# Two transformer layers with mLSTM, attention, SSD, pooling and product-key experts

A Trainium2 kernel in raw Bass, and a series of changes to it. Each change is traced through the code, then its result is given.

SP streams 436 weight units into a four-slot ring `raw` and modulation blocks into a four-slot `ada_ring`; ACT and GpSimd split each unit into two halves of high and low parts for TensorE. TensorE fills two rings of four PSUM banks: ACT mostly empties `psA` and DVE `psD`, with `a_ready`/`a_drained` and `d_ready`/`d_drained` counting fills and frees. DVE also reduces the modulation blocks in `ada_block`, normalises, adds residuals and picks the top experts. In the expert stage `U`, a view of `arena`, holds 128 rows: 64 take Gelu results early, and 64 start as ones that collect the gates and are multiplied by late Gelu results. Semaphores written by hand order everything across engines, and `own` makes an engine wait for its own instruction.

## The inputs

The reference program's inputs, by name, type and shape:

~~~text
x: float32 [1, 256, 1024]
c: float32 [1, 1024]
positions: int32 [1, 256]
ada_w: float32 [1, 1024, 6144]
ada_b: float32 [1, 6144]
norm1_g: float32 [1, 1024]
norm2_g: float32 [1, 1024]
normf_g: float32 [1024]
w_in: float32 [1, 1024, 5640]
b_in: float32 [1, 5640]
conv_w: float32 [1, 4, 1024]
conv_b: float32 [1, 1024]
m_norm_g: float32 [1, 512]
p_mlstm: float32 [1, 512, 1024]
p_moba: float32 [1, 512, 1024]
w_out: float32 [1, 1024, 1024]
w_gate: float32 [1, 1024, 2816]
w_up: float32 [1, 1024, 2816]
w_down: float32 [1, 2816, 1024]
c_2: float32 [1, 1024]
w_ada_2: float32 [1, 1024, 6144]
b_ada_2: float32 [1, 6144]
norm_mix_2: float32 [1, 1024]
norm_ffn_2: float32 [1, 1024]
w_in_2: float32 [1, 1024, 3088]
pool_w_2: float32 [1, 4, 128, 128]
pool_b_2: float32 [1, 4, 128]
pool_scale_2: float32 [1, 4, 128]
conv_w_2: float32 [1, 4, 1536]
conv_b_2: float32 [1, 1536]
dt_bias_2: float32 [1, 16]
a_log_2: float32 [1, 16]
d_skip_2: float32 [1, 16]
ssd_norm_2: float32 [1, 1024]
w_out_2: float32 [1, 1536, 1024]
w_query_2: float32 [1, 1024, 2048]
sub_keys1_2: float32 [1, 8, 128, 128]
sub_keys2_2: float32 [1, 8, 128, 128]
expert_down_2: float32 [1, 16384, 1024]
expert_up_2: float32 [1, 16384, 1024]
norm_final_2: float32 [1024]
~~~

## The kernel

This version passes the check below. Parts that the changes do not touch are left out, as marked.

~~~python
from contextlib import ExitStack, contextmanager
import concourse.bass as bass
from concourse import mybir
F32 = mybir.dt.float32
F32R = mybir.dt.float32r
I32 = mybir.dt.int32
U32 = mybir.dt.uint32
ALU = mybir.AluOpType
ACT = mybir.ActivationFunctionType
AX = mybir.AxisListType
P = 128
T = 256
NT = T // P
D = 1024
KC = D // P
MH, MD = 4, 128
AH, AD = 8, 64
FF = 2816
FC = FF // P
CONV = 4
SH, SP = 16, 64
SG = 2
POOLS = (2, 4, 8, 16)
NPOOL = len(POOLS)
XBC = 12
MIXC = NPOOL + KC
Z2_Z, Z2_POOL = XBC, XBC + KC
QH, NK, TOPK = 8, 128, 16
EPS = 1e-6
FAR = -1e30
LOWEST = -3.0e38
LATE = 64
EARLY = LATE - 16
MAGIC = 12582912.0
TWO_PI = (6.28125, 0.0019350051879882812, 3.0199157663446432e-07)
PI_BELOW = 3.1415925
Z_MQ, Z_MK, Z_MO, Z_GA, Z_GB, Z_N = 0, 4, 8, 12, 20, 28
TOK_BLOCKS = 4
COLS = {}
# ... lines 40 to 46 left out
NCOLS = sum(w for _, w in COLS.values())
STREAM = (("gates", 1), ("tok", 16), ("feat", 28), ("proj", 8), ("wout", 8), ("gateup", 44), ("down", 22),
          ("dt", 1), ("win2", 24), ("wout2", 12), ("query", 16), ("expert_down", 128), ("expert_up", 128))
UNITS = sum(n for _, n in STREAM)
SLOTS = 4
HALF = 512
RING_A = (("ssq1", 1), ("mixers", 48), ("ssq2", 1), ("gate", 22),
          ("ssqf", 1), ("ssq_mix", 1), ("win2", 20), ("ssd_decay", 20), ("ssq_ssd", 1), ("ssq_ffn", 1), ("query", 16),
          ("experts", 128), ("expert_up", 4), ("ssq_final", 1))
RING_D = (("gates", 1), ("tok", 8), ("gate_cols", 1), ("attn_scores", 8), ("m_decay", 4), ("m_scores", 4),
# ... lines 57 to 59 left out
BANKS = 4
def starts(stages):
    at, n = {}, 0
    for name, count in stages:
        at[name] = n
        n += count
    return at
A_AT, D_AT = starts(RING_A), starts(RING_D)
BESIDE_Z = {8: ("qkT", 0), 9: ("qkT", 2), 10: ("qkT", 4), 11: ("qkT", 6), 17: ("probsT", 0), 18: ("probsT", 2),
            19: ("probsT", 4), 20: ("probsT", 6), 21: ("attn", 0), 22: ("attn", 2)}
MIXER_BANKS = {}
# ... lines 71 to 75 left out
def decay_bank(h):
    return A_AT["ssd_decay"] + h + min(h // 2 + 1, NPOOL)
def pool_bank(g):
    return A_AT["ssd_decay"] + 3 * g
class Count:
    def __init__(self):
        self.n = 0
        self.loop = None
    def value(self, back=0):
        return self.n - back if self.loop is None else self.loop + (self.n - back)
@contextmanager
def repeat(eng, times, per):
    before = {c: c.n for c in per}
    with eng.Fori(0, times) as i:
        for c, k in per.items():
            c.loop = i * k
        yield i
    for c, k in per.items():
        assert c.n - before[c] == k, (c.n - before[c], k)
        c.loop, c.n = None, before[c] + k * times
class Own:
    def __init__(self, eng, sem):
        self.eng, self.sem, self.count = eng, sem, Count()
    def __call__(self, ins):
        ins.then_inc(self.sem, 1)
        self.count.n += 1
        self.eng.wait_ge(self.sem, self.count.value())
class Fill:
    def __init__(self, pe, psum, ready, drained):
        self.pe, self.psum, self.ready, self.drained, self.count = pe, psum, ready, drained, Count()
    def bank(self):
        n = self.count.n
        self.count.n += 1
        assert n >= BANKS or self.count.loop is None
        if n >= BANKS:
            self.pe.wait_ge(self.drained, self.count.value(BANKS))
        return self.psum[:, n % BANKS, :]
    def full(self, ins):
        ins.then_inc(self.ready, 1)
class Empty:
    def __init__(self, eng, psum, ready, drained):
        self.eng, self.psum, self.ready, self.drained, self.count = eng, psum, ready, drained, Count()
    def bank(self):
        n = self.count.n
        self.count.n += 1
        self.eng.wait_ge(self.ready, self.count.value())
        return self.psum[:, n % BANKS, :]
    def free(self, ins, settle=False):
        ins.then_inc(self.drained, 1)
        if settle:
            self.eng.wait_ge(self.drained, self.count.value())
def two_mixers_program(nc, x, c, c_2, pos, cols_in, bias_tok, pool_w, keys, ada, ada2, gates, tok, feat, proj,
                       wout, gateup, down, dt, win2, wout2, query, expert_down, expert_up, out):
    with ExitStack() as ctx:
        def sb(name, shape, dt=F32):
            return ctx.enter_context(nc.sbuf_tensor(name, shape, dt))
        sems = {}
        def sem(name):
            if name not in sems:
                sems[name] = ctx.enter_context(nc.semaphore(name))
            return sems[name]
        psA = ctx.enter_context(nc.psum_tensor("psA", [P, BANKS, 512], F32))
        psD = ctx.enter_context(nc.psum_tensor("psD", [P, BANKS, 512], F32))
        MAP = 4096 + 2048 + 2048 + 2048 + 2048 + 4096 + 32768
        sb("map", [P, MAP])
        map_at = nc.sbuf_base - 4 * MAP
        def at_place(name, at, n, dt=F32):
            return nc.alloc_sbuf_tensor_at(name, [P, n], dt, offset=map_at + 4 * at)
        RAW, HI, LO, X_AT, M_AT, H_AT, ARENA = 0, 4096, 6144, 8192, 10240, 12288, 16384
# ... lines 145 to 181 left out
        ADA_SLOTS = 4
# ... lines 183 to 197 left out
        TOKS_AT = ADA_SLOTS * D + 2 * D + 2048 + Z_N * T
        def split_in(name, at, n):
            return [at_place(name + k, ARENA + at + i * n * T, n * T, F32R)[:, :].rearrange("p (k t) -> p k t", t=T)
                    for i, k in enumerate(("_hi", "_lo"))]
        yaT = part(arena, TOKS_AT, 4, T)
        ymT = part(arena, TOKS_AT + 1024, MH, T)
        PROBS_AT = TOKS_AT + 2048 + 1024 + NT * MH * (MD + 1) + 2048 + 2048 + 2048
# ... lines 205 to 207 left out
        F_AT = ADA_SLOTS * D + 2 * D + 2048
# ... lines 209 to 231 left out
        PADDED = T + 16
# ... lines 233 to 242 left out
        U = arena[:, :].rearrange("p (e t) -> p e t", t=T)
        def row(i):
            return late[:, i * T:(i + 1) * T]
# ... lines 246 to 277 left out
        ONEHOTS = 4
        hot = part(spare, 0, ONEHOTS, 2, NK)
        def col(name, j=0, n=1, parts=P):
            a, w = COLS[name]
            assert j + n <= w
            return cols[0:parts, a + j:a + j + n]
        def sel(h, heads):
            return ident[0:heads, h:h + 1].broadcast_to([heads, P])
# ... lines 286 to 292 left out
        def _(sp):
            sp.dma_start(cols[:, :], cols_in[:, :]).then_inc(sem("cols_in"), 16)
            sp.dma_start(c_row[:, 0, :], c.broadcast_to([P, D])).then_inc(sem("c_in"), 16)
            units, adas = Count(), Count()
            def load(src):
                n = units.n
                units.n += 1
                if n >= SLOTS:
                    v = 2 * (n - SLOTS) + 2
                    sp.wait_ge(lo_ready, v if units.loop is None else units.loop * 2 + v)
                sp.dma_start(raw[:, n % SLOTS * 1024:(n % SLOTS + 1) * 1024], src).then_inc(raw_full[n % SLOTS], 16)
            def load_ada(src):
                n = adas.n
                adas.n += 1
                if n >= ADA_SLOTS:
                    sp.wait_ge(ada_used, adas.value(ADA_SLOTS))
                sp.dma_start(ada_ring[:, n % ADA_SLOTS, :], src).then_inc(ada_full[n % ADA_SLOTS], 16)
            def stream(src, n, beside=None):
                turns, rest = divmod(n, 4)
                with repeat(sp, turns, {units: 4, adas: 4} if beside else {units: 4}) as i:
                    for j in range(4):
                        load(src(i * 4 + j))
                        if beside:
                            load_ada(beside(i * 4 + j))
                for j in range(turns * 4, n):
                    load(src(j))
            for j in range(ADA_SLOTS):
                load_ada(ada[j])
            sp.dma_start(xT[:, :, :], x[:, :, :]).then_inc(sem("x_in"), 16)
            load(gates[0])
            with repeat(sp, 3, {adas: 4}) as i:
                for j in range(4):
                    load_ada(ada[i * 4 + (j + 4)])
            for j in range(3):
                load(tok[j])
            sp.dma_start(pos_i[:, :], pos[:, :]).then_inc(sem("pos_in"), 16)
            sp.dma_start(b_tok, bias_tok.rearrange("a b -> () (a b)").broadcast_to([P, 2048]).rearrange(
                "p (a b) -> p a b", a=TOK_BLOCKS)).then_inc(sem("b_tok_in"), 16)
            sp.dma_start(c_row[:, 1, :], c_2.broadcast_to([P, D])).then_inc(sem("c_in"), 16)
            load(tok[3])
            stream(lambda u: tok[u + 4], 12, lambda u: ada[u + 16])
            stream(lambda u: feat[u], 8, lambda u: ada[u + 28])
            stream(lambda u: feat[u + 8], 20)
            stream(lambda u: proj[u], 8, lambda u: ada[u + 36])
            stream(lambda u: wout[u], 4, lambda u: ada[u + 44])
            stream(lambda u: wout[u + 4], 4)
            stream(lambda u: gateup[u], 44, lambda u: ada2[u])
            for j in range(44, 48):
                load_ada(ada2[j])
            stream(lambda u: down[u], 22)
            load(dt[0])
            stream(lambda u: win2[u], 24)
            sp.wait_ge(d_drained, D_AT["down"] + 4)
            sp.dma_start(pool_wt, pool_w[:, :, :]).then_inc(sem("pool_w_in"), 16)
            sp.dma_start(keysT, keys[:, :, :]).then_inc(sem("keys_in"), 16)
            stream(lambda u: wout2[u], 12)
            stream(lambda u: query[u], 16)
            stream(lambda u: expert_down[u], 128)
            stream(lambda u: expert_up[:, u, :], 128)
            sp.wait_ge(sem("y_ready"), KC)
            sp.dma_start(out[:, :, :], mT[:, :, :]).then_inc(sem("out_stored"), 16)
            sp.wait_ge(sem("out_stored"), 16)
        @block.gpsimd
        def _(pool):
# ... lines 357 to 364 left out
            own(nc.gpsimd.affine_select(out=mask_st[:, 0:P], in_=mask_st[:, 0:P], compare_op=ALU.is_ge, fill=FAR,
                                        base=0, pattern=[[1, P]], channel_multiplier=-1))
            nc.gpsimd.memset(ones[:, :], 1.0).then_inc(sem("consts"), 1)
            halves = Count()
            with repeat(pool, UNITS // 4, {halves: 8}):
# ... lines 370 to 378 left out
        def _(act):
            A = Empty(act, psA, a_ready, a_drained)
            own = Own(act, sem("act_own"))
            def silu_c(k):
                act.wait_ge(sem("c_in"), 16 * (k + 1))
                nc.scalar.activation(c_row[:, k, :], c_row[:, k, :], ACT.Silu).then_inc(sem("c_act"), 1)
            silu_c(0)
            halves = Count()
            def next_stage():
                next_stage.n += 1
# ... lines 389 to 399 left out
            def split(n_units=1):
                for _ in range(2 * n_units):
                    split_half()
# ... lines 403 to 409 left out
            def norm_modulated(sq, shifts, ready):
                root(xT[:, :, :], sq, D, ready)
                for j in range(KC):
                    norm_modulated.n += 1
                    act.wait_ge(sem("xn_ready"), norm_modulated.n)
                    nc.scalar.activation(h_hi[:, j, :], sq[:, j, :], ACT.Identity, bias=shifts[:, j:j + 1],
                                         scale=1.0).then_inc(sem("h_hi"), 1)
# ... lines 417 to 446 left out
            def m_silu(first):
                for j in range(first, first + 4):
                    act.wait_ge(sem("conv_ready"), j + 1)
                    nc.scalar.activation(convT[:, j, :], convT[:, j, :], ACT.Silu,
                                         bias=col("conv_b", j)).then_inc(sem("m_qk"), 1)
            def softmax_exp(first):
                act.wait_ge(sem("nmx"), first // 4 + 1)
# ... lines 454 to 465 left out
            def z_sigmoid(a, b):
                act.wait_ge(a_drained, MIXER_BANKS["z", b - 1] + 1)
                nc.scalar.activation(zT[:, a:b, :], zT[:, a:b, :], ACT.Sigmoid).then_inc(sem("sig_ready"), 1)
            def m_root():
                act.wait_ge(sem("m_ms"), 1)
                nc.scalar.activation(m_stat[:, 3, :], m_stat[:, 2, :], ACT.Sqrt, bias=eps[:, 0:1],
                                     scale=1.0 / MD).then_inc(sem("m_rms"), 1)
            def upper_y(j):
                nc.scalar.copy(y_hi[:, j, :], ymT[:, j, :] if j < MH else yaT[:, j - MH, :]).then_inc(sem("y_hi"), 1)
            beside = {10: lambda: m_silu(0), 11: lambda: m_silu(4), 12: lambda: softmax_exp(0),
                      13: lambda: softmax_exp(2), 14: lambda: softmax_exp(4), 15: lambda: softmax_exp(6),
                      16: lambda: m_decay_exp(0), 17: lambda: m_decay_exp(2), 19: lambda: z_sigmoid(Z_MO, 14),
                      20: lambda: z_sigmoid(14, 20), 23: m_root, 25: lambda: z_sigmoid(20, 25)}
            for u in range(8, Z_N):
# ... lines 480 to 494 left out
                if u == 24:
                    act.wait_ge(a_drained, MIXER_BANKS["attn", 3] + 1)
                    for j in range(4):
                        upper_y(MH + j)
# ... lines 499 to 504 left out
            def upper_m(j):
                act.wait_ge(sem("merged"), j + 1)
                nc.scalar.copy(h_hi[:, j, :], mT[:, j, :]).then_inc(sem("m_hi"), 1)
            for j in range(KC):
                split(1)
# ... lines 510 to 515 left out
            def f_upper(j):
                act.wait_ge(d_drained, j + (D_AT["up"] + 1))
                nc.scalar.copy(f_hi[:, j, :], fT[:, j, :]).then_inc(sem("f_hi"), 1)
            def gate(j):
                split(2)
                A.free(nc.scalar.activation(fT[:, j, :], A.bank()[:, 0:T], ACT.Silu))
# ... lines 522 to 538 left out
            next_stage()
            nc.scalar.activation(a_col[0:SH, 0:1], col("a_log", parts=SH), ACT.Exp).then_inc(sem("a_exp"), 1)
            log1p_exp(1)
            with repeat(act, XBC // 4, {A.count: 4, halves: 8}) as i:
# ... lines 543 to 545 left out
            def xbc_silu(j):
                act.wait_ge(sem("conv2_ready"), j + 1)
                nc.scalar.activation(xbcT[:, j, :], xbcT[:, j, :], ACT.Silu,
                                     bias=col("conv_b2", j)).then_inc(sem("xbc"), 1)
            for j in range(KC):
                if j < KC - 1:
# ... lines 552 to 571 left out
            for j in range(MIXC):
                if j < NPOOL:
                    act.wait_ge(d_drained, D_AT["pool"] + j + 1)
                else:
                    act.wait_ge(sem("ssd_normed"), j - NPOOL + 1)
                nc.scalar.copy(mix_hi[:, j, :], mixT[:, j, :]).then_inc(sem("mix_hi"), 1)
            next_stage()
            split(12)
            norm_modulated(xn2, mods[:, 1, 3 * KC:4 * KC], lambda k: (d_drained, D_AT["wout2"] + k + 1))
            next_stage()
            for j in range(2 * QH):
                split(1)
                b = A.bank()
                if j >= 4:
                    act.wait_ge(d_ready, D_AT["scores"] + j - 4 + 1)
                A.free(nc.scalar.copy(xn2[:, j % 4, :], b[:, 0:T]))
            act.wait_ge(d_drained, D_AT["scores"] + 2 * QH)
            next_stage()
            def activate(dst):
                split(1)
                A.free(nc.scalar.activation(dst, A.bank()[:, 0:T], ACT.Gelu))
            with repeat(act, EARLY // 4, {A.count: 4, halves: 8}) as i:
                for j in range(4):
                    activate(U[:, i * 4 + j, :])
                    nc.scalar.copy(U[:, i * 4 + (j + P - LATE), :], ones[:, :].unsqueeze(1).broadcast_to([P, 2, P]))
            with repeat(act, (P - LATE - EARLY) // 4 - 1, {A.count: 4, halves: 8}) as i:
                for j in range(4):
                    activate(U[:, i * 4 + (j + EARLY), :])
            act.wait_ge(sem("gate_args"), 1)
            nc.scalar.activation(picked[:, 2, :], picked[:, 2, :], ACT.Exp).then_inc(sem("gate_exp"), 1)
            nc.scalar.copy(U[:, P - LATE + EARLY:P, :].rearrange("p e t -> p (e t)").rearrange(
                "p (n k) -> p n k", k=P), ones[:, :].unsqueeze(1).broadcast_to([P, 2 * (LATE - EARLY), P])).then_inc(
                sem("ones_set"), 1)
            for j in range(4):
                activate(U[:, P - LATE - 4 + j, :])
            late_n = Count()
            act.wait_ge(d_drained, D_AT["picksT"] + 3)
            def activate_late():
                split(1)
                n = late_n.n
                late_n.n += 1
                if n >= 4:
                    act.wait_ge(sem("late_used"), late_n.value(4))
                A.free(nc.scalar.activation(late_act[:, n % 4, :], A.bank()[:, 0:T], ACT.Gelu))
            for j in range(4):
                activate_late()
            with repeat(act, LATE // 4 - 1, {A.count: 4, halves: 8, late_n: 4}):
                for j in range(4):
                    activate_late()
            def u_upper(j, slot):
                nc.scalar.copy(u_hi[:, slot, :], U[:, j, :]).then_inc(sem("u_hi"), 1)
            def next_expert(j, slot):
                split(1)
                u_upper(j, slot)
            next_stage()
            act.wait_ge(d_drained, D_AT["spread"] + T)
            act.wait_ge(sem("late_used"), LATE)
            u_upper(0, 0)
            u_upper(1, 1)
# ... lines 631 to 638 left out
        def _(dve):
            Dr = Empty(dve, psD, d_ready, d_drained)
            own = Own(dve, sem("dve_own"))
            V = nc.vector
# ... lines 643 to 646 left out
            ada_n = Count()
            def ada_block(which, j):
                n = ada_n.n
                ada_n.n += 1
                s = n % ADA_SLOTS
                at = 16 * (n // ADA_SLOTS + 1)
                dve.wait_ge(ada_full[s], at if ada_n.loop is None else ada_n.loop * 4 + at)
                V.scalar_tensor_tensor(out=ada_ring[:, s, :], in0=ada_ring[:, s, :], scalar=1.0,
                                       in1=c_row[:, which, :], op0=ALU.mult, op1=ALU.mult,
                                       accum_out=mods[:, which, bass.ds(j, 1)]).then_inc(ada_used, 1)
            def ada_bias(which, lo, hi, bias):
                dve.wait_ge(ada_used, 48 * which + hi * KC)
                own(V.tensor_tensor(mods[:, which, lo * KC:hi * KC], mods[:, which, lo * KC:hi * KC],
                                    col(bias, lo * KC, (hi - lo) * KC), ALU.add))
            def gains(which, k, vec, name):
                own(V.scalar_tensor_tensor(out=scale_cols[:, k, :], in0=mods[:, which, vec * KC:(vec + 1) * KC],
                                           scalar=1.0, in1=col(name, 0, KC), op0=ALU.add, op1=ALU.mult))
            def inverse_root(name):
                dve.wait_ge(a_drained, A_AT[name] + 1)
                own(V.reciprocal(rinv[:, :], rms[:, :]))
            def scaled(dst, src, gain, signal):
                for j in range(KC):
                    V.scalar_tensor_tensor(out=dst[:, j, :], in0=src[:, j, :], scalar=gain[:, j:j + 1],
                                           in1=rinv[:, :], op0=ALU.mult, op1=ALU.mult).then_inc(sem(signal), 1)
            def norm_modulated(name, xn_, gain, shift):
                if name != "ssq1":
                    inverse_root(name)
                for j in range(KC + 1):
                    if j < KC:
                        V.scalar_tensor_tensor(out=xn_[:, j, :], in0=xT[:, j, :], scalar=gain[:, j:j + 1],
                                               in1=rinv[:, :], op0=ALU.mult,
                                               op1=ALU.mult).then_inc(sem("xn_ready"), 1)
                    if j >= 1:
                        norm_modulated.n += 1
                        dve.wait_ge(sem("h_hi"), norm_modulated.n)
                        V.scalar_tensor_tensor(out=h_lo[:, j - 1, :], in0=xn_[:, j - 1, :],
                                               scalar=shift[:, j - 1:j], in1=h_hi[:, j - 1, :].bitcast(F32),
                                               op0=ALU.add, op1=ALU.subtract).then_inc(sem("h_lo"), 1)
            norm_modulated.n = 0
            def lower(dst, src, upper, signal):
                V.tensor_tensor(dst, src, upper.bitcast(F32), ALU.subtract).then_inc(sem(signal), 1)
# ... lines 688 to 715 left out
            R = slice(0, MH)
# ... lines 717 to 742 left out
            def other_mods(first):
                for j in range(first, first + 4):
                    ada_block(0, j)
# ... lines 746 to 769 left out
            def convs(j, src, dst, weights, ready, first):
                w = COLS[weights][0]
                for back in range(CONV):
                    for k in range(4):
                        tap = cols[:, bass.ds(j * CONV + (w + k * CONV + CONV - 1 - back), 1)]
                        if back == 0:
                            dve.wait_ge(a_drained, j + (first + k + 1))
                            ins = V.tensor_scalar(dst[:, j + k, :], src[:, j + k, :], tap, None, ALU.mult)
                        else:
# ... lines 779 to 785 left out
                        else:
                            ins.then_inc(ready, 1)
            with repeat(dve, 2 * MH // 4, {own.count: 4 * (CONV - 1), ada_n: 4}) as i:
                for k in range(4):
                    ada_block(0, i * 4 + (k + 28))
                convs(i * 4, zT, convT, "conv_w", sem("conv_ready"), A_AT["mixers"])
            b = Dr.bank()
            Dr.free(V.tensor_copy(m_cols.rearrange("p k h t -> p k t h"),
                                  b[:, 0:16].rearrange("p (k t h) -> p k t h", k=2, t=NT)), settle=True)
            dve.sem_inc(sem("m_cols"), 1)
            for h in range(AH):
                b = Dr.bank()
                own(V.tensor_tensor_reduce(probs[:, h, 0:P], b[:, 0:P], mask_ts[:, P:T], 1.0, LOWEST,
                                           ALU.add, ALU.max, mx[:, 2 * h:2 * h + 1]))
                Dr.free(V.tensor_tensor_reduce(probs[:, h, P:3 * P], b[:, P:3 * P], mask_ts[:, :], 1.0, LOWEST,
                                               ALU.add, ALU.max, mx[:, 2 * h + 1:2 * h + 2]), settle=True)
                if h % 4 == 3:
                    V.tensor_scalar(nmx[:, 2 * h - 6:2 * h + 2], mx[:, 2 * h - 6:2 * h + 2], -(AD ** -0.5), None,
                                    ALU.mult).then_inc(sem("nmx"), 1)
            for h in range(MH):
                b = Dr.bank()
                V.tensor_tensor(mw[:, h, T:3 * P], b[:, P:T], mask_st[:, 0:P], ALU.add)
                Dr.free(V.tensor_tensor(mw[:, h, 0:T], b[:, 0:T], mask_st[:, :], ALU.add), settle=True)
                dve.sem_inc(sem("m_args"), 1)
            dve.wait_ge(sem("exps"), AH * NT)
            own(V.reciprocal(rsums, sums))
            for h in range(AH):
                for t in range(NT):
                    p = probs[:, h, 0:P] if t == 0 else probs[:, h, P:3 * P]
                    k = h * NT + t
                    V.tensor_scalar(p, p, rsums[:, k:k + 1], None, ALU.mult).then_inc(sem("probs"), 1)
            for h in range(MH):
                dve.wait_ge(sem("m_w"), 2 * h + 2)
                Dr.free(V.scalar_tensor_tensor(out=mw[:, h, :], in0=Dr.bank()[:, 0:3 * P], scalar=MD ** -0.5,
# ... lines 820 to 848 left out
            def lower_m(j):
                dve.wait_ge(sem("m_hi"), j + 1)
                lower(h_lo[:, j, :], mT[:, j, :], h_hi[:, j, :], "m_lo")
# ... lines 852 to 862 left out
            def residual(j, bank, gate_col):
                return V.scalar_tensor_tensor(out=xT[:, j, :], in0=bank, scalar=gate_col[:, j:j + 1],
                                              in1=xT[:, j, :], op0=ALU.mult, op1=ALU.add)
            def residual_all(gate_col):
                for k in range(BANKS):
                    b = Dr.bank()
                    residual(2 * k, b[:, 0:T], gate_col)
                    Dr.free(residual(2 * k + 1, b[:, T:2 * T], gate_col), settle=True)
            for j in range(KC):
                if j < 4:
                    ada_block(0, j + 44)
                if j == 4:
                    ada_bias(0, 3, 6, "ada_b")
                    gains(0, 1, 4, "norm2")
                Dr.free(residual(j, Dr.bank()[:, 0:T], mods[:, 0, 2 * KC:3 * KC]), settle=True)
            norm_modulated("ssq2", xn, scale_cols[:, 1, :], mods[:, 0, 3 * KC:4 * KC])
            def f_lower(j):
                dve.wait_ge(sem("f_hi"), j + 1)
                lower(f_lo[:, j, :], fT[:, j, :], f_hi[:, j, :], "f_lo")
            dve.wait_ge(sem("c_act"), 2)
            def up_chunk(j, behind=True):
                for k in range(2):
                    ada_block(1, j * 2 + k)
                b = Dr.bank()
                dve.wait_ge(a_drained, j + (A_AT["gate"] + 1))
                Dr.free(V.tensor_tensor(fT[:, j, :], b[:, 0:T], fT[:, j, :], ALU.mult))
                if behind:
                    f_lower(j - 1)
            up_chunk(0, False)
            up_chunk(1)
            with repeat(dve, 5, {Dr.count: 4, ada_n: 8}) as i:
                for j in range(4):
                    up_chunk(i * 4 + (j + 2))
            f_lower(FC - 1)
            for j in range(44, 48):
                ada_block(1, j)
            ada_bias(1, 0, 6, "ada_b2")
            residual_all(mods[:, 0, 5 * KC:6 * KC])
            inverse_root("ssqf")
            scaled(xT, xT, col("normf", 0, KC), "x_normed")
            dve.wait_ge(sem("x_normed"), KC)
            gains(1, 0, 1, "norm_mix")
            norm_modulated("ssq_mix", xn2, scale_cols[:, 0, :], mods[:, 1, 0:KC])
            gains(1, 1, 4, "norm_ffn")
            S = slice(0, SH)
            own(V.memset(r_s[S, :], 0.0))
            Dr.free(V.tensor_scalar(r_f[S, :], Dr.bank()[S, 0:T], col("dt_bias", parts=SH), None, ALU.add),
                    settle=True)
            log1p_exp(1, SH)
# ... lines 912 to 931 left out
            def ssd_weights(h):
                g = h // (SH // SG)
                dve.wait_ge(a_drained, decay_bank(h) + 1)
                for s, (a, e) in enumerate(((0, T), (T, 3 * P))):
                    w = ssd_w[:, h % 4, a:e]
                    V.scalar_tensor_tensor(out=w, in0=w, scalar=s_cols[:, 1, s, h:h + 1], in1=cbT[:, g, a:e],
                                           op0=ALU.mult, op1=ALU.mult).then_inc(sem("ssd_w"), 1)
            def ssd_out(j):
                Dr.free(V.scalar_tensor_tensor(out=mixT[:, NPOOL + j, :], in0=xbcT[:, j, :], scalar=col("d_skip", j),
                                               in1=Dr.bank()[:, 0:T], op0=ALU.mult, op1=ALU.add), settle=True)
                V.tensor_tensor(mixT[:, NPOOL + j, :], mixT[:, NPOOL + j, :], z2T[:, Z2_Z + j, :],
                                ALU.mult).then_inc(sem("ssd_y"), 1)
            bufs = [pool_a, pool_b]
            def pool_sums():
                dve.wait_ge(a_drained, pool_bank(NPOOL - 1) + 1)
                own(V.tensor_copy(pool_a[:, :, 16:PADDED], z2T[:, Z2_POOL:Z2_POOL + NPOOL, :]))
                for g in range(NPOOL):
                    w = POOLS[g] // 2
                    a, b = bufs[g % 2], bufs[(g + 1) % 2]
                    own(V.tensor_tensor(b[:, g:NPOOL, 16:PADDED], a[:, g:NPOOL, 16:PADDED],
                                        a[:, g:NPOOL, 16 - w:PADDED - w], ALU.add))
            def pool_means():
                wins = [bufs[(g + 1) % 2][:, g, 16:PADDED] for g in range(NPOOL)]
                for g, win in enumerate(wins):
                    own(V.scalar_tensor_tensor(out=win, in0=inv_t[:, 0, :], scalar=1.0 / POOLS[g], in1=win,
                                               op0=ALU.max, op1=ALU.mult))
                    V.tensor_tensor(win, win, z2T[:, Z2_POOL + g, :], ALU.subtract).then_inc(sem("pooled"), 1)
            dve.wait_ge(sem("xbc"), XBC)
            for j in range(KC):
                ssd_weights(2 * j)
                ssd_weights(2 * j + 1)
                if j >= 1:
                    ssd_out(j - 1)
                if j == KC - 2:
                    pool_sums()
            ssd_out(KC - 1)
            pool_means()
            for g in range(NPOOL):
                Dr.free(V.tensor_scalar(mixT[:, g, :], Dr.bank()[:, 0:T], col("pool_b", g), col("pool_scale", g),
                                        ALU.add, ALU.mult))
            inverse_root("ssq_ssd")
            scaled(mixT[:, NPOOL:MIXC, :], mixT[:, NPOOL:MIXC, :], col("ssd_norm", 0, KC), "ssd_normed")
            for j in range(MIXC):
                dve.wait_ge(sem("mix_hi"), j + 1)
                lower(mix_lo[:, j, :], mixT[:, j, :], mix_hi[:, j, :], "mix_lo")
            residual_all(mods[:, 1, 2 * KC:3 * KC])
            norm_modulated("ssq_ffn", xn2, scale_cols[:, 1, :], mods[:, 1, 3 * KC:4 * KC])
            for j in range(2 * QH):
                Dr.free(V.tensor_copy(scores[:, :, j, :], Dr.bank()[:, 0:NT * NK].rearrange("p (t n) -> p t n", t=NT)),
                        settle=j == 2 * QH - 1)
            own(V.tensor_tensor_scan(iota_k, ones[:, :], mask_ts[:, 0:P], -1.0, ALU.add, ALU.max))
            def step(fn):
                for t in range(NT):
                    dve.wait_ge(own.sem, own.count.value(1))
                    dve.sem_inc(sem("top_steps"), 1)
                    fn(t).then_inc(own.sem, 1)
                    own.count.n += 1
# ... lines 989 to 994 left out
            flat = scores.rearrange("p t j n -> p (t j) n")
            with repeat(dve, QH, {own.count: NT * 20}) as h:
                step(lambda t: V.tensor_copy(work[:, t, :, :], flat[:, bass.ds(h * 2 + t * 2 * QH, 2), :]))
                for z in range(2):
# ... lines 999 to 1013 left out
            for z, pick in ((0, pick_a), (1, pick_b)):
                for i in range(TOPK):
                    last = V.scalar_tensor_tensor(out=eq[:, i, :, :], in0=pick, scalar=float(i),
                                                  in1=idx[:, :, z, i:i + 1].broadcast_to([P, NT * QH, TOPK]),
                                                  op0=ALU.is_equal, op1=ALU.mult)
                own(last)
                own(V.tensor_reduce(picked[:, z, :], eq.rearrange("p i a k -> p (a k) i"), AX.X, ALU.add))
            gates = picked[:, 2, :].rearrange("p (a k) -> p a k", k=TOPK)
            V.tensor_tensor(gates, top_v, top_v[:, :, 0:1].broadcast_to([P, NT * QH, TOPK]),
                            ALU.subtract).then_inc(sem("gate_args"), 1)
            dve.wait_ge(sem("gate_exp"), 1)
            own(V.tensor_reduce(mx, gates, AX.X, ALU.add))
            own(V.reciprocal(rsums, mx))
            V.tensor_tensor(gates, gates, rsums.unsqueeze(2).broadcast_to([P, NT * QH, TOPK]),
                            ALU.mult).then_inc(sem("picked"), 1)
            for z in range(3):
                Dr.free(V.tensor_copy(picksT[:, z, :], Dr.bank()[:, 0:T]), settle=True)
            hots = Count()
            def one_hots(t):
                n = hots.n
                hots.n += 1
                if n >= ONEHOTS:
                    dve.wait_ge(d_ready, hots.value(ONEHOTS) + D_AT["spread"])
                h = hot[:, n % ONEHOTS, :, :]
                V.tensor_scalar(h[:, 0, :], iota_k, picksT[:, 0, bass.ds(t, 1)], None,
                                ALU.is_equal).then_inc(sem("one_hots"), 1)
                V.tensor_scalar(h[:, 1, :], iota_k, picksT[:, 1, bass.ds(t, 1)], picksT[:, 2, bass.ds(t, 1)],
                                ALU.is_equal, ALU.mult).then_inc(sem("one_hots"), 1)
            def gate_experts(t):
                u = U[:, :, bass.ds(t, 1)].rearrange("p e t -> p (e t)")
                Dr.free(V.tensor_tensor(u, Dr.bank()[:, 0:P], u, ALU.mult))
            late_n = Count()
            def multiply_late(j):
                n = late_n.n
                late_n.n += 1
                dve.wait_ge(a_drained, late_n.value() + (A_AT["experts"] + P - LATE))
                dve.wait_ge(d_drained, Dr.count.value())
                V.tensor_tensor(U[:, j, :], late_act[:, n % 4, :], U[:, j, :], ALU.mult).then_inc(sem("late_used"), 1)
                dve.wait_ge(sem("late_used"), late_n.value())
            for t in range(4):
                one_hots(t)
            dve.wait_ge(a_drained, A_AT["experts"] + P - LATE)
            dve.wait_ge(sem("ones_set"), 1)
            def four_tokens(t, late):
                for k in range(4):
                    one_hots(t + (k + 4))
                    if k == 3 and late is not None:
                        multiply_late(late)
                    gate_experts(t + k)
            four_tokens(0, None)
            for j in range(1, 4):
                four_tokens(4 * j, P - LATE + j - 1)
            with repeat(dve, LATE // 4 - 2, {hots: 16, Dr.count: 16, late_n: 4}) as i:
                for j in range(4):
                    four_tokens(i * 16 + 4 * (j + 4), i * 4 + (P - LATE + j + 3))
            for j in range(LATE - 4, LATE):
                if j < LATE - 1:
                    four_tokens(4 * j, P - LATE + j - 1)
            for t in range(T - 4, T):
                gate_experts(t)
            for j in range(P - 2, P):
                multiply_late(j)
            def u_lower(j, slot, n):
                dve.wait_ge(sem("u_hi"), n)
                lower(u_lo[:, slot, :], U[:, j, :], u_hi[:, slot, :], "u_lo")
            with repeat(dve, P // 4, {late_n: 0}) as i:
                for j in range(4):
                    u_lower(i * 4 + j, j, i * 4 + (j + 1))
            dve.wait_ge(a_drained, A_AT["expert_up"])
            for k in range(BANKS):
                dve.wait_ge(a_ready, A_AT["expert_up"] + k + 1)
                b = psA[:, (A_AT["expert_up"] + k) % BANKS, :]
                residual(2 * k, b[:, 0:T], mods[:, 1, 5 * KC:6 * KC])
                residual(2 * k + 1, b[:, T:2 * T], mods[:, 1, 5 * KC:6 * KC]).then_inc(a_drained, 1)
            inverse_root("ssq_final")
            scaled(mT, xT, col("norm_final", 0, KC), "y_ready")
        @block.tensor
        def _(pe):
            A = Fill(pe, psA, a_ready, a_drained)
# ... lines 1093 to 1096 left out
            def half():
                n = halves.n
                halves.n += 1
                pe.wait_ge(lo_ready, halves.value())
                s = slice(n % SLOTS * HALF, (n % SLOTS + 1) * HALF)
                return w_hi[:, s], w_lo[:, s]
            def begun(ins):
                if halves.n > 1:
                    ins.then_inc(half_used, 1)
            def stage_ends():
                pe.drain().then_inc(half_used, 1)
# ... lines 1108 to 1121 left out
            def half_blocks(b, w, rhs, first, last, ready=None):
# ... lines 1123 to 1128 left out
                return done
            def unit(R, rhs, ready=None, beside=None):
                b = R.bank()
                for h in range(2):
                    done = half_blocks(b, half(), rhs, 4 * h, h == 1, ready)
                    if h == 1:
                        R.full(done)
                    if beside:
                        beside(h)
            def columns(R, n, rhs, second=None, ends=True, ready=None):
                per = 4 if second is None else 8
                turns, rest = divmod(n, per)
                def body(count, ready=None):
                    for j in range(count):
                        unit(R if second is None or j % 2 == 0 else second, rhs, ready if j == 0 else None)
# ... lines 1144 to 1146 left out
                counts = {halves: 2 * per, R.count: 4}
                if second is not None:
                    counts[second.count] = 4
                if turns:
                    with repeat(pe, turns, counts):
                        body(per)
                body(rest)
                if ends:
                    stage_ends()
            def row_unit(banks, rhs, first, last, R=None, beside=None):
                for h in range(2):
                    w = half()
                    for k in range(4):
                        n = 4 * h + k
                        done = product(banks[n // 2][:, (n % 2) * T:(n % 2 + 1) * T],
                                       [part_[:, k * P:(k + 1) * P] for part_ in w], rhs,
                                       start=first and n % 2 == 0, stop=last, opens=k == 0)
                        if last and n % 2 == 1:
                            R.full(done)
                    if beside:
                        beside(h)
            def row_blocks(n, rhs, ready):
                banks = [Dr.bank() for _ in range(BANKS)]
                def one(k, first=False, last=False):
                    pe.wait_ge(*ready(k))
                    row_unit(banks, [part_[:, k, :] for part_ in rhs], first, last, Dr)
                one(0, first=True)
                turns, rest = divmod(n - 2, 4)
                with repeat(pe, turns, {halves: 8}) as i:
                    for j in range(4):
                        one(i * 4 + (j + 1))
                for j in range(rest):
                    one(turns * 4 + 1 + j)
                one(n - 1, last=True)
                stage_ends()
            pe.wait_ge(sem("consts"), 1)
            ssq(xn)
            h_parts = (h_hi, h_lo)
            unit(Dr, h_parts, lambda k: (sem("h_lo"), k + 1))
            stage_ends()
            for blk in range(TOK_BLOCKS):
                bs = [Dr.bank() for _ in range(NT)]
                for kc in range(KC):
                    w = half()
                    for t in range(NT):
                        last = product(bs[t], [part_[:, kc, t * P:(t + 1) * P] for part_ in h_parts], w,
                                       start=kc == 0, stop=kc == KC - 1, opens=t == 0)
                        if kc == KC - 1:
                            Dr.full(last)
            stage_ends()
# ... lines 1197 to 1214 left out
            def attn_scores(h):
                pe.wait_ge(a_drained, MIXER_BANKS["qkT", 2 * (h // 2) + 1] + 1)
                lo = (h % 2) * AD
                q, k = qkT[lo:lo + AD, 0, h // 2, :], qkT[lo:lo + AD, 1, h // 2, :]
# ... lines 1219 to 1221 left out
            def m_decay(h):
                pe.wait_ge(sem("neg_m"), 1)
                b = Dr.bank()
                Dr.full(mm(b[:, 0:T], sel(h, MH), r_f[0:MH, :], start=True, stop=True))
# ... lines 1226 to 1237 left out
            def attn_out(pr):
                b = A.bank()
                for z in range(2):
                    h = 2 * pr + z
                    pe.wait_ge(a_drained, MIXER_BANKS["probsT", h] + 1)
                    o = b[z * AD:(z + 1) * AD, :]
                    mm(o[:, 0:T], v_tok[:, 0, h * AD:(h + 1) * AD], probsT[:, h, 0:T],
# ... lines 1245 to 1353 left out
            def key_scores(j):
                pe.wait_ge(a_drained, A_AT["query"] + j + 1)
                b = Dr.bank()
                for t in range(NT):
# ... lines 1358 to 1383 left out
            def two_tokens(_):
                spread()
                spread()
# ... lines 1387 to 1391 left out
            def expert(j, n, first=False, last=False):
                pe.wait_ge(sem("u_lo"), n)
                s = j % 4
                row_unit(banks, (u_hi[:, s, :], u_lo[:, s, :]), first, last, A)
# ... lines 1396 to 1403 left out
def kernel(**inputs):
# ... lines 1405 to 1409 left out
    def chunks(v):
        return v.reshape(-1, P).T
    def columns(w):
        n = w.shape[1] // P
        return np.ascontiguousarray(w.reshape(KC, P, n, P).transpose(2, 1, 0, 3)).reshape(n, P, D)
    def padded(at):
        out = np.zeros((D, P), f32)
        for src, to in at:
            out[:, to:to + src.shape[1]] = src
        return columns(out)
# ... lines 1420 to 1473 left out
    aps = {n: nc.dram_tensor(n, v.shape, mybir.dt.from_np(v.dtype), kind="ExternalInput").ap()
           for n, v in arrays.items()}
    out = nc.dram_tensor("out", (P, KC, T), F32, kind="ExternalOutput").ap()
# ... lines 1477 to 1481 left out
~~~

## The check

Each version is built for the chip and then run in the instruction-level simulator with its race detector on. The run must end, and the outputs must be finite and agree with the reference within bounds. A version can fail by a data race (a PSUM bank conflict among them), a semaphore race, a deadlock, NaN or inf, wrong values, a read of memory that it has not written, or a refusal by the build. The simulator fills memory that was never written with NaN and refuses most reads of bytes that still belong to an earlier tile.

## Change 1, to the kernel above

~~~diff
--- before.py
+++ after.py
@@ -336,10 +336,10 @@
             stream(lambda u: proj[u], 8, lambda u: ada[u + 36])
             stream(lambda u: wout[u], 4, lambda u: ada[u + 44])
             stream(lambda u: wout[u + 4], 4)
-            stream(lambda u: gateup[u], 44, lambda u: ada2[u])
-            for j in range(44, 48):
-                load_ada(ada2[j])
-            stream(lambda u: down[u], 22)
+            stream(lambda u: gateup[u], 4)
+            stream(lambda u: gateup[u + 4], 40, lambda u: ada2[u])
+            stream(lambda u: down[u], 8, lambda u: ada2[u + 40])
+            stream(lambda u: down[u + 8], 14)
             load(dt[0])
             stream(lambda u: win2[u], 24)
             sp.wait_ge(d_drained, D_AT["down"] + 4)
@@ -594,16 +594,14 @@
                 for j in range(4):
                     activate(U[:, i * 4 + j, :])
                     nc.scalar.copy(U[:, i * 4 + (j + P - LATE), :], ones[:, :].unsqueeze(1).broadcast_to([P, 2, P]))
-            with repeat(act, (P - LATE - EARLY) // 4 - 1, {A.count: 4, halves: 8}) as i:
+            with repeat(act, 2, {A.count: 4, halves: 8}) as i:
                 for j in range(4):
                     activate(U[:, i * 4 + (j + EARLY), :])
             act.wait_ge(sem("gate_args"), 1)
             nc.scalar.activation(picked[:, 2, :], picked[:, 2, :], ACT.Exp).then_inc(sem("gate_exp"), 1)
-            nc.scalar.copy(U[:, P - LATE + EARLY:P, :].rearrange("p e t -> p (e t)").rearrange(
-                "p (n k) -> p n k", k=P), ones[:, :].unsqueeze(1).broadcast_to([P, 2 * (LATE - EARLY), P])).then_inc(
-                sem("ones_set"), 1)
-            for j in range(4):
-                activate(U[:, P - LATE - 4 + j, :])
+            with repeat(act, (P - LATE - EARLY) // 4 - 2, {A.count: 4, halves: 8}) as i:
+                for j in range(4):
+                    activate(U[:, i * 4 + (j + EARLY + 8), :])
             late_n = Count()
             act.wait_ge(d_drained, D_AT["picksT"] + 3)
             def activate_late():
@@ -881,8 +879,6 @@
                 lower(f_lo[:, j, :], fT[:, j, :], f_hi[:, j, :], "f_lo")
             dve.wait_ge(sem("c_act"), 2)
             def up_chunk(j, behind=True):
-                for k in range(2):
-                    ada_block(1, j * 2 + k)
                 b = Dr.bank()
                 dve.wait_ge(a_drained, j + (A_AT["gate"] + 1))
                 Dr.free(V.tensor_tensor(fT[:, j, :], b[:, 0:T], fT[:, j, :], ALU.mult))
@@ -892,9 +888,11 @@
             up_chunk(1)
             with repeat(dve, 5, {Dr.count: 4, ada_n: 8}) as i:
                 for j in range(4):
+                    for k in range(2):
+                        ada_block(1, i * 8 + (2 * j + k))
                     up_chunk(i * 4 + (j + 2))
             f_lower(FC - 1)
-            for j in range(44, 48):
+            for j in range(40, 48):
                 ada_block(1, j)
             ada_bias(1, 0, 6, "ada_b2")
             residual_all(mods[:, 0, 5 * KC:6 * KC])
@@ -942,14 +940,14 @@
                 V.tensor_tensor(mixT[:, NPOOL + j, :], mixT[:, NPOOL + j, :], z2T[:, Z2_Z + j, :],
                                 ALU.mult).then_inc(sem("ssd_y"), 1)
             bufs = [pool_a, pool_b]
-            def pool_sums():
-                dve.wait_ge(a_drained, pool_bank(NPOOL - 1) + 1)
-                own(V.tensor_copy(pool_a[:, :, 16:PADDED], z2T[:, Z2_POOL:Z2_POOL + NPOOL, :]))
-                for g in range(NPOOL):
-                    w = POOLS[g] // 2
-                    a, b = bufs[g % 2], bufs[(g + 1) % 2]
-                    own(V.tensor_tensor(b[:, g:NPOOL, 16:PADDED], a[:, g:NPOOL, 16:PADDED],
-                                        a[:, g:NPOOL, 16 - w:PADDED - w], ALU.add))
+            def pool_sums(g):
+                if g == 0:
+                    dve.wait_ge(a_drained, pool_bank(NPOOL - 1) + 1)
+                    own(V.tensor_copy(pool_a[:, :, 16:PADDED], z2T[:, Z2_POOL:Z2_POOL + NPOOL, :]))
+                w = POOLS[g] // 2
+                a, b = bufs[g % 2], bufs[(g + 1) % 2]
+                own(V.tensor_tensor(b[:, g:NPOOL, 16:PADDED], a[:, g:NPOOL, 16:PADDED],
+                                    a[:, g:NPOOL, 16 - w:PADDED - w], ALU.add))
             def pool_means():
                 wins = [bufs[(g + 1) % 2][:, g, 16:PADDED] for g in range(NPOOL)]
                 for g, win in enumerate(wins):
@@ -962,8 +960,8 @@
                 ssd_weights(2 * j + 1)
                 if j >= 1:
                     ssd_out(j - 1)
-                if j == KC - 2:
-                    pool_sums()
+                if j >= KC - NPOOL:
+                    pool_sums(j - (KC - NPOOL))
             ssd_out(KC - 1)
             pool_means()
             for g in range(NPOOL):
@@ -1021,6 +1019,7 @@
             gates = picked[:, 2, :].rearrange("p (a k) -> p a k", k=TOPK)
             V.tensor_tensor(gates, top_v, top_v[:, :, 0:1].broadcast_to([P, NT * QH, TOPK]),
                             ALU.subtract).then_inc(sem("gate_args"), 1)
+            own(V.memset(U[:, P - LATE + EARLY:P, :], 1.0))
             dve.wait_ge(sem("gate_exp"), 1)
             own(V.tensor_reduce(mx, gates, AX.X, ALU.add))
             own(V.reciprocal(rsums, mx))
@@ -1053,7 +1052,6 @@
             for t in range(4):
                 one_hots(t)
             dve.wait_ge(a_drained, A_AT["experts"] + P - LATE)
-            dve.wait_ge(sem("ones_set"), 1)
             def four_tokens(t, late):
                 for k in range(4):
                     one_hots(t + (k + 4))
~~~

The change starts the `ada2` loads and `ada_block` calls two `up_chunk` calls later, spreads `pool_sums` over four iterations, regroups expert activations, and moves filling the top of `U` from ACT to DVE. Two things are to be checked: whether the waits among `load_ada`, `load` and `ada_block` form no cycle, and whether the `memset` of `U` follows every earlier use of those bytes.

Before `gateup`, SP has made 48 `ada` loads, so `load_ada` holds `ada2[k]` until `ada_used` reaches 45 + k, which block `ada2[k - 4]` supplies. That block follows `up_chunk` (k - 4)//2 + 1, which needs `gateup` units up to k - 1, or k + 1 with ACT splitting two units ahead, all that the four half slots allow. SP has by then loaded unit k + 4. `ada2[44]` follows `down[4]`, while block `ada2[40]`, for which it waits, needs `gateup` and at most `down[1]`. Loads and blocks both number 40 + 8, and no circle forms. `pool_sums(0)` now runs at j = 4, but `ssd_weights(9)` just before it has already awaited `A_AT["ssd_decay"]` + 14, past the + 10 of its own wait.

DVE's last selection scratch is read in `own(V.tensor_reduce(picked[:, z, :], ...))`, which is awaited, and PE's sixteen score banks are already drained. In the kernel above ACT fills these rows behind `gate_args`, so no use of them as scratch is later than the subtraction, which stands ahead of the `memset` in DVE's own queue. Ahead of `gate_args`, ACT writes rows 0–55 and 64–111 of `U`; afterwards it writes 56–63. The `memset` takes rows 112–127, which ACT no longer writes, and `own` completes it before `gate_experts`. ACT's ones precede activation 64 on a queue that the Trainium skill's PSUM page calls strict FIFO, so the `a_drained` wait covers them.

Verdict: it passes the check.

Result: the version passed the check.

## Change 2, to the kernel above

~~~diff
--- before.py
+++ after.py
@@ -1021,6 +1021,7 @@
             gates = picked[:, 2, :].rearrange("p (a k) -> p a k", k=TOPK)
             V.tensor_tensor(gates, top_v, top_v[:, :, 0:1].broadcast_to([P, NT * QH, TOPK]),
                             ALU.subtract).then_inc(sem("gate_args"), 1)
+            own(V.memset(U[:, P - LATE + EARLY:P, :], 1.0))
             dve.wait_ge(sem("gate_exp"), 1)
             own(V.tensor_reduce(mx, gates, AX.X, ALU.add))
             own(V.reciprocal(rsums, mx))
@@ -1053,7 +1054,6 @@
             for t in range(4):
                 one_hots(t)
             dve.wait_ge(a_drained, A_AT["experts"] + P - LATE)
-            dve.wait_ge(sem("ones_set"), 1)
             def four_tokens(t, late):
                 for k in range(4):
                     one_hots(t + (k + 4))
~~~

The change adds a DVE `memset` of `U[:, P - LATE + EARLY:P, :]` to 1.0 after `gate_args` and drops the DVE wait on `ones_set`. Two things are to be checked: whether the `a_drained` wait before `four_tokens` covers every ACT write of ones into `U`, and whether the `memset` is ordered against the `nc.scalar.copy` to the same range.

ACT writes ones into rows 64–111 inside the loop of 48 activations and into rows 112–127 after the 60th activation; four `activate` calls follow. DVE waits for `A_AT["experts"] + P - LATE`, which is 64 activations. The Trainium skill's PSUM page calls ScalarE's queue strict FIFO, so the 64th stands behind every copy of ones, and this wait covers them.

The subtraction into `gates` increments `gate_args`; the `memset` of rows 112–127 is the next DVE instruction. ACT's `nc.scalar.copy` to the same rows stands behind `act.wait_ge(sem("gate_args"), 1)`, which the subtraction alone satisfies. The `memset` increments `dve_own`, which ACT does not wait on there, and DVE reaches the `memset` without waiting for the copy: `gate_exp` is awaited after it and is raised before the copy.

So ACT may write those rows while the `memset` is still running. Both store 1.0 ahead of the first `gate_experts`, so a chip's numbers would not change, but the check refuses two unordered writes: a data race.

Verdict: it fails with a data race.

Result: the version failed with a data race.

~~~text
RaceCondition: Single-core race (core 0)
WRITE(arena_57) without proper synchronization with prior op WRITE(arena_57) which is DVE instruction #1005, but this WRITE is only synchronized with DVE instructions through #1004.
Prior Instruction I-4935 : DVE Memset out=[dt.float32@arena_57_set+28672:[[32768, 128], [1, 4096]]] mode=Const constant=1065353216  update:S[dve_own]++1
Current Instruction I-2631 : ACT TensorCopy out=[dt.float32@arena_57_set+28672:[[32768, 128], [1, 4096]]] in=[dt.float32@ones_set:[[128, 128], [0, 32], [1, 128]]]  update:S[ones_set]++1
~~~

## Change 3, on top of change 1

~~~diff
--- before.py
+++ after.py
@@ -967,11 +967,19 @@
             for g in range(NPOOL):
                 Dr.free(V.tensor_scalar(mixT[:, g, :], Dr.bank()[:, 0:T], col("pool_b", g), col("pool_scale", g),
                                         ALU.add, ALU.mult))
-            inverse_root("ssq_ssd")
-            scaled(mixT[:, NPOOL:MIXC, :], mixT[:, NPOOL:MIXC, :], col("ssd_norm", 0, KC), "ssd_normed")
-            for j in range(MIXC):
+            def lower_mix(j):
                 dve.wait_ge(sem("mix_hi"), j + 1)
                 lower(mix_lo[:, j, :], mixT[:, j, :], mix_hi[:, j, :], "mix_lo")
+            for j in range(NPOOL):
+                lower_mix(j)
+            inverse_root("ssq_ssd")
+            for j in range(KC + 1):
+                if j < KC:
+                    y = mixT[:, NPOOL + j, :]
+                    V.scalar_tensor_tensor(out=y, in0=y, scalar=col("ssd_norm", j), in1=rinv[:, :], op0=ALU.mult,
+                                           op1=ALU.mult).then_inc(sem("ssd_normed"), 1)
+                if j >= 1:
+                    lower_mix(NPOOL + j - 1)
             residual_all(mods[:, 1, 2 * KC:3 * KC])
             norm_modulated("ssq_ffn", xn2, scale_cols[:, 1, :], mods[:, 1, 3 * KC:4 * KC])
             for j in range(2 * QH):
~~~

The change lowers the four pool chunks of `mixT` before `inverse_root("ssq_ssd")` and interleaves the remaining `lower_mix` calls one chunk behind the `ssd_norm` scaling. Two things are to be checked: whether ACT can signal the first `NPOOL` counts of `mix_hi` without DVE work placed after them, and whether each later `lower_mix` reads its `mixT` chunk only after the scaled value is written.

The pool loop's four `Dr.free` calls raise `d_drained` to `D_AT["pool"] + 4`, and they stand before `lower_mix(0)`. ACT's copy j below `NPOOL` waits for `D_AT["pool"] + j + 1` and then increments `mix_hi`. Ahead of these copies ACT must free the `ssq_ssd` bank, since copy 4 needs `ssd_normed`, whose scaling needs that bank's root. The version it starts from waits for that bank directly after the pool loop, so freeing it takes no later DVE work. The first four counts therefore arrive.

In turn j the scaling writes chunk `NPOOL + j` and raises `ssd_normed` to j + 1. Then `lower_mix(NPOOL + j - 1)` waits for `mix_hi` ≥ `NPOOL + j`. ACT's copy behind that count waited for `ssd_normed` ≥ j, which is the completion of the scaling of chunk `NPOOL + j - 1`, issued one turn earlier. The read thus follows the scaled write through two semaphores, and no wait names a later scaling. Four calls plus eight give `MIXC` = 12 signals of `mix_lo`, in the same order.

Verdict: it passes the check.

Result: the version passed the check.

## Change 4, on top of change 3

~~~diff
--- before.py
+++ after.py
@@ -594,7 +594,7 @@
                 for j in range(4):
                     activate(U[:, i * 4 + j, :])
                     nc.scalar.copy(U[:, i * 4 + (j + P - LATE), :], ones[:, :].unsqueeze(1).broadcast_to([P, 2, P]))
-            with repeat(act, 2, {A.count: 4, halves: 8}) as i:
+            with repeat(act, (P - LATE - EARLY) // 4 - 1, {A.count: 4, halves: 8}) as i:
                 for j in range(4):
                     activate(U[:, i * 4 + (j + EARLY), :])
             act.wait_ge(sem("gate_args"), 1)
~~~

The change sets the turn count of the ACT expert loop before the `gate_args` wait to `(P - LATE - EARLY) // 4 - 1`, leaving the loop after it as it is. Two things are to be checked: whether the loops up to `activate_late` take exactly `P - LATE` expert banks and write each `U` row once, and whether ACT's `A.count` and `halves` stay in step with PE.

The first loop takes 48 banks. The changed loop runs (128 - 64 - 48)//4 - 1 = 3 turns, so 12 banks into rows 48–59. The untouched loop runs 2 turns from row `EARLY + 8` = 56, so 8 banks into rows 56–63. That is 68 banks where `P - LATE` is 64: activations 61–64 write rows 56–59 again, and 65–68 write rows 60–63.

DVE waits for `a_drained` ≥ `A_AT["experts"] + P - LATE`, which activation 64 satisfies. `gate_experts(0)` then reads and writes column 0 of all 128 rows, 60–63 included. Activation 65 waits in `A.bank()` for `a_ready`, not for that multiply, so ACT's Gelu write into `U` and DVE's write are unordered: a data race, and wrong values whichever lands first.

ACT also drifts from PE: 68 + 64 = 132 banks against 128 filled. The 129th would come from the `expert_up` stage, whose `expert` waits on `u_lo` and so on an ACT `u_upper` issued later. That deadlock lies 64 activations beyond the race.

Verdict: it fails with a data race.

Result: the version failed with a data race.

~~~text
RaceCondition: Single-core race (core 0)
WRITE(arena_57) without proper synchronization with prior op WRITE(arena_57) which is DVE instruction #1022, but this WRITE is only synchronized with DVE instructions through #1019.
Prior Instruction I-5151 : DVE TensorTensor wait:S[d_ready]>=128 out=[dt.float32@arena_57_set:[[32768, 128], [256, 128]]] in=[dt.float32@psD_set+1536:[[2048, 128], [1, 128]], dt.float32@arena_57_set:[[32768, 128], [256, 128]]] op=AluOpType.mult  update:S[d_drained]++1
Current Instruction I-2786 : ACT Activation out=[dt.float32@arena_57_set:R[Activation_tmp_2784][[32768, 128], [1, 256]]] in=[dt.float32@psA_set:[[2048, 128], [1, 256]], 0, 1, 0] func=ActivationFunctionType.Gelu  update:S[a_drained]++1
~~~

## Change 5, on top of change 1

~~~diff
--- before.py
+++ after.py
@@ -337,9 +337,13 @@
             stream(lambda u: wout[u], 4, lambda u: ada[u + 44])
             stream(lambda u: wout[u + 4], 4)
             stream(lambda u: gateup[u], 4)
-            stream(lambda u: gateup[u + 4], 40, lambda u: ada2[u])
-            stream(lambda u: down[u], 8, lambda u: ada2[u + 40])
-            stream(lambda u: down[u + 8], 14)
+            with repeat(sp, 5, {units: 8, adas: 4}) as i:
+                for j in range(8):
+                    load(gateup[i * 8 + (j + 4)])
+                    if j % 2 == 1:
+                        load_ada(ada2[i * 4 + (j // 2 + 16)])
+            stream(lambda u: down[u], 12, lambda u: ada2[u + 36])
+            stream(lambda u: down[u + 12], 10)
             load(dt[0])
             stream(lambda u: win2[u], 24)
             sp.wait_ge(d_drained, D_AT["down"] + 4)
@@ -797,6 +801,8 @@
                                            ALU.add, ALU.max, mx[:, 2 * h:2 * h + 1]))
                 Dr.free(V.tensor_tensor_reduce(probs[:, h, P:3 * P], b[:, P:3 * P], mask_ts[:, :], 1.0, LOWEST,
                                                ALU.add, ALU.max, mx[:, 2 * h + 1:2 * h + 2]), settle=True)
+                if h % 2 == 1:
+                    ada_block(1, h // 2)
                 if h % 4 == 3:
                     V.tensor_scalar(nmx[:, 2 * h - 6:2 * h + 2], mx[:, 2 * h - 6:2 * h + 2], -(AD ** -0.5), None,
                                     ALU.mult).then_inc(sem("nmx"), 1)
@@ -805,6 +811,7 @@
                 V.tensor_tensor(mw[:, h, T:3 * P], b[:, P:T], mask_st[:, 0:P], ALU.add)
                 Dr.free(V.tensor_tensor(mw[:, h, 0:T], b[:, 0:T], mask_st[:, :], ALU.add), settle=True)
                 dve.sem_inc(sem("m_args"), 1)
+                ada_block(1, h + 4)
             dve.wait_ge(sem("exps"), AH * NT)
             own(V.reciprocal(rsums, sums))
             for h in range(AH):
@@ -879,6 +886,8 @@
                 lower(f_lo[:, j, :], fT[:, j, :], f_hi[:, j, :], "f_lo")
             dve.wait_ge(sem("c_act"), 2)
             def up_chunk(j, behind=True):
+                for k in range(2):
+                    ada_block(1, j * 2 + k)
                 b = Dr.bank()
                 dve.wait_ge(a_drained, j + (A_AT["gate"] + 1))
                 Dr.free(V.tensor_tensor(fT[:, j, :], b[:, 0:T], fT[:, j, :], ALU.mult))
@@ -888,11 +897,9 @@
             up_chunk(1)
             with repeat(dve, 5, {Dr.count: 4, ada_n: 8}) as i:
                 for j in range(4):
-                    for k in range(2):
-                        ada_block(1, i * 8 + (2 * j + k))
                     up_chunk(i * 4 + (j + 2))
             f_lower(FC - 1)
-            for j in range(40, 48):
+            for j in range(44, 48):
                 ada_block(1, j)
             ada_bias(1, 0, 6, "ada_b2")
             residual_all(mods[:, 0, 5 * KC:6 * KC])
@@ -1019,7 +1026,6 @@
             gates = picked[:, 2, :].rearrange("p (a k) -> p a k", k=TOPK)
             V.tensor_tensor(gates, top_v, top_v[:, :, 0:1].broadcast_to([P, NT * QH, TOPK]),
                             ALU.subtract).then_inc(sem("gate_args"), 1)
-            own(V.memset(U[:, P - LATE + EARLY:P, :], 1.0))
             dve.wait_ge(sem("gate_exp"), 1)
             own(V.tensor_reduce(mx, gates, AX.X, ALU.add))
             own(V.reciprocal(rsums, mx))
@@ -1052,6 +1058,7 @@
             for t in range(4):
                 one_hots(t)
             dve.wait_ge(a_drained, A_AT["experts"] + P - LATE)
+            dve.wait_ge(sem("ones_set"), 1)
             def four_tokens(t, late):
                 for k in range(4):
                     one_hots(t + (k + 4))
@@ -1151,7 +1158,7 @@
                 body(rest)
                 if ends:
                     stage_ends()
-            def row_unit(banks, rhs, first, last, R=None, beside=None):
+            def row_unit(banks, rhs, first, last, R):
                 for h in range(2):
                     w = half()
                     for k in range(4):
@@ -1161,8 +1168,6 @@
                                        start=first and n % 2 == 0, stop=last, opens=k == 0)
                         if last and n % 2 == 1:
                             R.full(done)
-                    if beside:
-                        beside(h)
             def row_blocks(n, rhs, ready):
                 banks = [Dr.bank() for _ in range(BANKS)]
                 def one(k, first=False, last=False):
@@ -1182,7 +1187,7 @@
             h_parts = (h_hi, h_lo)
             unit(Dr, h_parts, lambda k: (sem("h_lo"), k + 1))
             stage_ends()
-            for blk in range(TOK_BLOCKS):
+            for _ in range(TOK_BLOCKS):
                 bs = [Dr.bank() for _ in range(NT)]
                 for kc in range(KC):
                     w = half()
~~~

The change re-spaces `ada2` loads from index 16, adds `ada_block(1, ...)` calls beside the attention scores and the mLSTM decays, returns others to `up_chunk`, replaces the `U` `memset` with an `ones_set` wait, and tidies PE helpers. Two things are to be checked: whether each `ada_block` matches one `load_ada` in ring order, and whether `ones_set` is incremented once `U` holds its ones.

The loop over `convs` ends with `ada_block(0, 35)`, so 36 blocks are used when the attention scores start. At h = 1 `ada_block(1, 0)` is call n = 36: slot 0, waiting for `ada_full[0]` ≥ 16 * (36//4 + 1) = 160. In ring order load 36 is `ada[36]`, not `ada2[0]`, so even the contents would be wrong; `ada2[0]` to `ada2[15]` are not loaded at all.

SP issues `ada[36]` after `load(proj[0])`, unit 45, which waits for `lo_ready` ≥ 84, both halves of `feat[24]`. ACT at u = 12 calls `softmax_exp(0)`, which waits for `nmx` ≥ 1, raised by DVE at h = 3. Parked there, ACT frees no bank; PE can run at most four `psA` banks further and `w_hi` holds four halves, so `feat[24]` is out of reach. DVE waits on SP, SP on the splitting, ACT on DVE: a deadlock.

The `ones_set` wait is a second fault, since the version it starts from has no printed increment of it, but DVE stops long before it.

Verdict: it deadlocks.

Result: the version deadlocked.

~~~text
DeadlockException: Deadlock detected!
simulate(): machine quiescent with 28 timeline(s) still parked — deadlock:
  core 0 I-10629: parked on SemWait { wait: SyncWait { sync_type: semaphore, id: 109, ant_name: Some("lo_ready"), wait_mode: sem_ge_reg, wait_value: None, wait_reg: Some("SP_tmp_337") }, receive_overhead_ns: 0 }
  core 0 I-1088: parked on SemWait { wait: SyncWait { sync_type: semaphore, id: 108, ant_name: Some("hi_ready"), wait_mode: sem_ge_reg, wait_value: None, wait_reg: Some("Pool_tmp_1085") }, receive_overhead_ns: 35 }
  core 0 I-1089: parked on DeviceAcquire { device: Engine { engine: Pool, component: WAIT_STAGE }, role: OTHER, parts: DeviceParts { mask: 65535, mode: 0 } }
  core 0 I-10937: parked on DeviceAcquire { device: Engine { engine: DVE, component: WAIT_STAGE }, role: OTHER, parts: DeviceParts { mask: 65535, mode: 0 } }
[cut]
~~~
